# A change to a kernel

A Trainium2 kernel in raw Bass. Each change is traced through the code before it is run; then its result is given, and at the end why.

## The inputs

From the reference program:

~~~python
D_MODEL = 1024
BATCH = 1
SEQ = 256
DEPTH = 2
GRID_W = 64
CTX_LEN = 256
D_MIX = 1024
HEAD_DIM = 64
EPS = 1e-6
A_GROUPS = 4
A_WIDTH = A_GROUPS * HEAD_DIM
CHUNK = 128
B_HEADS = 8
B_KV_HEADS = 2
B_GROUP = B_HEADS // B_KV_HEADS
B_WIDTH = B_HEADS * HEAD_DIM
B_KV_WIDTH = B_KV_HEADS * HEAD_DIM
Q_BLOCK = 128
ATTN_SCALE = HEAD_DIM ** -0.5
ROPE_THETA = 10000.0
HALF_ROT = HEAD_DIM // 2
ROPE_FREQS = HALF_ROT // 2
C_HEADS = 4
C_WIDTH = C_HEADS * HEAD_DIM
M_CHUNK = 128
F_BIAS_LO = 3.0
F_BIAS_HI = 6.0
SPLIT_SIZES = (A_WIDTH, A_WIDTH, A_WIDTH,
               B_WIDTH, B_KV_WIDTH, B_KV_WIDTH, B_WIDTH,
               C_WIDTH, C_WIDTH, C_WIDTH, C_WIDTH, C_WIDTH, 4 * C_HEADS)
D_IN = 3 * A_WIDTH + 2 * B_WIDTH + 2 * B_KV_WIDTH + 5 * C_WIDTH + 4 * C_HEADS
N_MIXERS = 2
N_A_LAYERS = (DEPTH + 1) // 2
N_B_LAYERS = DEPTH // 2
ATTN_SCALE_2 = HEAD_DIM ** -0.5
A_DILATED = ((128, 1), (512, 4), (2048, 16))
A_N_GROUPS = 3
B_HEADS_2 = D_MODEL // HEAD_DIM
def setup_inputs(seed=0):
    out = dict(first_inputs(seed))
    for name, value in second_inputs(seed + 1).items():
        if name != "x":
            out[name + "_2"] = value
    return out
def setup_inputs(seed=0):
    import zlib
    import numpy as np
    out = dict(_drawn_inputs(seed))
    spreads = {}
    factors = {'b_ada': 4.506,
     'g_norm': 5.502,
     'b_s': 8.0,
     'g_q': 8.0,
     'g_k': 8.0,
     'g_head': 8.0,
     'norm_mix_2': 8.0,
     'norm_ffn_2': 4.813,
     'rel_bias_2': 4.696,
     'a_q_norm_2': 8.0,
     'a_k_norm_2': 8.0,
     'b_f_bias_2': 8.0,
     'b_q_norm_2': 8.0,
     'b_k_norm_2': 8.0,
     'router_group_b_2': 7.751,
     'router_expert_b_2': 8.0}
    for name, (base, spread) in spreads.items():
        noise = np.random.default_rng([zlib.crc32(name.encode()), seed]).standard_normal(out[name].shape)
        drawn = base * np.exp(spread * noise) if base else spread * noise
        out[name] = __import__('jax').numpy.asarray(drawn.astype(out[name].dtype))
    for name, factor in factors.items():
        out[name] = (out[name] * factor).astype(out[name].dtype)
    return out
~~~

## The kernel

This version passes the check below. Parts that the changes do not touch are left out, as marked.

~~~python
from contextlib import ExitStack
import numpy as np
import concourse.bass as bass
from concourse import mybir
F32 = mybir.dt.float32
F32R = mybir.dt.float32r
ALU = mybir.AluOpType
ACT = mybir.ActivationFunctionType
AX = mybir.AxisListType
D = 1024
KB = D // 128
T = 4
# ... lines 13 to 27 left out
PLACES = ((0,), (0, 1), (1,), (1,))
EXPERTS = [(s, e) for e in range(4) for s in (1, 0, 2, 3)]
MOE_UNITS = [(x, t) for x, (s, _) in enumerate(EXPERTS) for t in PLACES[s]]
MOE_ITEMS = [(0, 0), (0, 1)] + [it for x in range(1, N_EXP) for it in ((x, 0), (x, 1), (x - 1, 2))] + [(N_EXP - 1, 2)]
# ... lines 32 to 36 left out
K_ID, K_J, K_U, K_L, K_MU, K_ML, K_ONE, K_COS, K_SIN, K_W4, K_EPS, K_D1, K_D2, K_D3, K_H, K_SIDES, K_SUM = \
    0, 128, 256, 384, 512, 640, 768, 896, 1024, 1152, 1156, 1157, 1165, 1168, 1192, 1208, 1210
NK = 1230
HANKEL = 384
# ... lines 41 to 43 left out
MODS_DURING = ((0, 1, 2), (10, 11))
GROUPS = ([(2, 4, 0), (2, 4, 1), (0, 2, 0), (0, 2, 1)], [(2, 4, 0), (2, 4, 1)])
UNITS_BLOCK1 = 20
def max_steps(group):
    t0, blocks, _ = group
# ... lines 49 to 68 left out
    for n, (lo, hi) in enumerate(CHUNKS):
# ... lines 70 to 94 left out
def build(nc, A, out):
    es = ExitStack()
    with es:
        def sb(name, cols, rows=128):
# ... lines 99 to 101 left out
        X = sb("X", T * D).rearrange("p (t d) -> p t d", t=T)
# ... lines 103 to 125 left out
        ones_r = split("ones_r", 128, nc.sbuf_base)
        sb("ones_r_room", 128)
        K = sb("K", NK)
# ... lines 129 to 147 left out
        small = sb("small", 1000)
# ... lines 149 to 161 left out
        YP = split("YP", 2 * KB * 256, xt_at).rearrange("p (s k n) -> p s k n", s=2, k=KB)
        ps = es.enter_context(nc.psum_tensor("ps", [128, 4096], F32))[:, :]
        hankel = nc.dram_tensor("hankel", [2, 3, 48, HANKEL], F32).ap()
        def bank(b, lo=0, hi=512):
            return ps[:, b * 512 + lo:b * 512 + hi]
# ... lines 167 to 170 left out
        eps = K[:, K_EPS:K_EPS + 1]
        pos = [0]
        def sm(cols):
            pos[0] += cols
            assert pos[0] <= 1000, pos
            return small[:, pos[0] - cols:pos[0]]
        ss, rstd = sm(4), sm(4)
        hs, hr = sm(40), sm(40)
        LF, LI, BB, Z = sm(32), sm(32), sm(64), sm(32)
        ZA, MX, Mm, TM, MT, NMT = sm(32), sm(32), sm(40), sm(32), sm(32), sm(32)
        args = sm(128)
        decay2 = sm(8).rearrange("p (j d a) -> p j d a", j=2, d=2)
        decay, wk, inter, expm = (args[:, 32 * n:32 * n + 32] for n in range(4))
        den = sm(8)
        gtmp = sm(64)
        lnm, lnv = sm(16), sm(16)
        zmax = sm(1)[0:32, :]
        NM, RS = sm(16), sm(16)
# ... lines 189 to 194 stand in the diff
                sem[name] = es.enter_context(nc.semaphore(name))
            return sem[name]
        full = [S(f"slot_full_{i}") for i in range(RING)]
# ... lines 198 to 200 left out
        for name in ("const_in", "rows_in", "rows_late", "x_in", "oh_in", "chain_dve", "chain_act", "pe_freed", "dve_freed",
                     "vec_T", "vec_cols", "silu_e", "silu_done", "ada_sums", "ada_cols", "mods_done",
                     "sq_sum", "xs", "xs_T", "xt_act", "xt_dve", "proj", "evict", "a2d", "d2a", "p2d", "d2p",
                     "p2a", "a2p", "row_scores", "row_max", "row_sum", "row_log", "max_rows", "max_T", "shift_rows", "scores", "probs",
                     "pv", "o_used", "ones_in", "rounded", "gate_rows", "gate_rows_sb", "yT", "yT_act", "yT_dve", "outp", "hk_ps", "hk_sb", "hk_out", "hk_in",
# ... lines 206 to 214 left out
            def up(self, name, k=1):
                self.n[name] = self.n.get(name, 0) + k
                return self.n[name]
# ... lines 218 to 233 left out
        def dma_item(sp, n):
            it = flat[n]
            s = full[n % RING]
            if it[0] == "bwf":
                src = A["b_w_in_2"][0, :, 3072:3088].rearrange("(k p) n -> p k n", p=128)
                dst = slot(n)[:, 0:KB * 16].rearrange("p (k n) -> p k n", k=KB)
            else:
# ... lines 241 to 243 left out
                src = w[layer, half * 512:half * 512 + 512, lo:hi].rearrange("(k p) n -> p k n", p=128)
                dst = slot(n)[:, 0:4 * (hi - lo)].rearrange("p (k n) -> p k n", k=4)
            sp.dma_start(dst, src).then_inc(s, 16)
# ... lines 247 to 300 left out
        def conv_used(i, m):
            x, part = MOE_ITEMS[m]
# ... lines 303 to 311 left out
        def _(sp):
# ... lines 313 to 315 left out
            def load(dst, src):
                sp.dma_start(dst, src).then_inc(S(rows_sem), 16)
# ... lines 318 to 340 left out
            sp.dma_start(K, A["consts"]).then_inc(S("const_in"), 16)
            while n < len(flat):
# ... lines 343 to 352 left out
                _, layer, x, part = flat[n]
# ... lines 354 to 361 left out
                if part < 2:
                    d4 = slot(n).rearrange("p (k w n) -> p k w n", k=4, w=2)
                    for w, name in enumerate(("w_gate_2", "w_up_2")):
                        src = A[name][layer, bass.ds(expert, 1), 512 * part:512 * part + 512, :]
                        sp.dma_start(d4[:, :, w, :], src.rearrange("e (k p) n -> p (e k) n", p=128)).then_inc(done, 16)
                else:
                    src = A["w_down_2"][layer, bass.ds(expert, 1)]
                    sp.dma_start(slot(n).rearrange("p (k n) -> p k n", k=2),
                                 src.rearrange("e (k p) n -> p (e k) n", p=128)).then_inc(done, 16)
                n += 1
            for t in LAT:
                sp.wait_ge(S("x_tile"), X_MOE[1] - 3 + t)
                sp.dma_start(out[0, (t - 2) * 128:(t - 1) * 128, :], X[:, t, :]).then_inc(S("out_done"), 16)
            sp.wait_ge(S("out_done"), 32)
        DQT = Pf[:, 0:3072].rearrange("p (a n) -> p a n", a=12)
        DKT = Pf[:, 3072:6144].rearrange("p (a n) -> p a n", a=12)
        DV = Pf[:, 6144:12672].rearrange("p (t g n) -> p t g n", t=2, g=3)
# ... lines 379 to 383 left out
        CUM = Qf[:, 4992:5024].rearrange("p (t h) -> p t h", t=2)
# ... lines 385 to 399 left out
        def block_weights(kind, l, chunks, k, n):
            lo = chunks[n][1]
# ... lines 402 to 404 left out
        def win_block(q):
# ... lines 406 to 408 left out
            cols = slice((k % 4) * w, (k % 4) * w + w)
            return it, slot(it)[:, cols], WH[:, q % 4, 0:w], WL[:, it % RING, cols]
        def win_block_used(q):
            return ("win_used", 7 * (q // 8) + q % 8 + 1) if q % 8 < 7 else ("proj", T * (q // 8 + 1))
        jrev = rounded[:, 0:128]
        ident_r, causal, both = rounded[:, 0:128], [rounded[:, 128:256], rounded[:, 256:384]], rounded[:, 384:400]
        PB = [Ef[:, 0:1024], PTf[:, 0:1024]]
        SHIFT1 = [split(f"SHIFT1_{n}", 512, p_at + 4 * (2 * n * D_IN + AV)) for n in range(2)]
# ... lines 417 to 422 stand in the diff
            return (0, 2, 4, 6)[n % 4] if n < ahead else 6
        def row_steps(l):
            return [(g, t, a) for g, group in enumerate(GROUPS[l]) for t, a in max_steps(group)]
        def dilated_chunks(half):
            out_ = []
            for g in range(3):
                lo = g * 3072 + half * 512
                out_ += [("q", lo, DQT[:, 4 * g:4 * g + 4, :]), ("k", lo + 1024, DKT[:, 4 * g:4 * g + 4, :]),
                         ("v", lo + 2048, DV[:, :, g, 64:1088].rearrange("p t (h n) -> p t h n", h=8)[:, :, :, 0:64])]
            return out_
        def forget_chunks():
            return [(kind, 1024 * a + 512 * h, (FQT[:, 4 * h:4 * h + 4, :], FKT[:, 4 * h:4 * h + 4, :],
                                                 FV[:, :, h, 64:1088].rearrange("p t (h n) -> p t h n", h=8)[:, :, :, 0:64])[a])
                    for a, kind in enumerate("qkv") for h in range(2)]
        def pool_block2(pool):
            def ones_between(region, blocks):
                chain = region.rearrange("p (b n) -> p b n", b=blocks)
                nc.gpsimd.memset(chain[:, :, 0:1024].rearrange("p b (h n) -> p b h n", h=8)[:, :, :, 0:64], 1.0
                                 ).then_inc(S("ones_in"), 1)
                nc.gpsimd.memset(chain[:, :, 1024:1088], 1.0).then_inc(S("ones_in"), 1)
# ... lines 443 to 450 stand in the diff
            for v in range(6):
                table(0, v, HBH[:, v], hk_hi[v])
            for v in range(4):
                table(1, v, HBL[:, v], hk_lo[v])
            for v in range(24):
                pool.wait_ge(S("scores"), UNITS_BLOCK1 + v + 1)
# ... lines 457 to 462 left out
            nc.gpsimd.tensor_copy(rounded[:, 128:384], K[:, K_MU:K_MU + 256]).then_inc(S("rounded"), 1)
            nc.gpsimd.tensor_copy(both, K[:, K_H:K_H + 16]).then_inc(S("rounded"), 1)
        def act_block2(act, c, link, norm, transposed_rows, evict, from_dve, rstd_small, exponentials, row_sums, row_logs, gate_rows_out, s_):
            def split_x(n, half):
# ... lines 467 to 469 left out
                s_.activation(YP[:, 0, ks], XR[:, ks], ACT.Copy).then_inc(S("y_hi"), 1)
# ... lines 471 to 486 left out
            def qkv(item_kind, chunks, first, gain, beside=None):
                def high(n, k):
                    high_of(item_kind, chunks, first, n, k)
                def transposed(dst, col):
                    for t in range(2):
                        act.wait_ge(S("p2a"), c.up("p2a"))
                        s_.activation(dst[:, :, 128 * t:128 * t + 128],
                                      bank(4 + t).rearrange("p (a n) -> p a n", a=4), ACT.Identity,
                                      scale=G2[:, col:col + 1]).then_inc(S("a2p"), 1)
# ... lines 496 to 503 left out
                act.wait_ge(S("pv"), c.at("units"))
                before = None
                for n, (kind, _, dst) in enumerate(chunks):
# ... lines 507 to 517 left out
                    if kind != "v":
                        rstd_small(hr[:, 0:16], hs[:, 0:16], HD)
                    before = (dst, gain + (kind == "k")) if kind != "v" else None
                assert before is None
# ... lines 522 to 528 stand in the diff
                for p in range(8):
                    row_sums(p, 8, NM2, RS2, [(i, lo, hi, 16 * i + 2 * p + t) for i in range(2)
                                              for t, (lo, hi) in enumerate(((0, 128), (128, 384)))])
                row_logs(RS2)
                for p in range(8):
                    x = exponentials(p, 384)
                    for i in range(2):
                        for b, cols in enumerate((slice(0, 256), slice(256, 384))):
                            ins = s_.activation(PB2[:, p % 2, i, cols], x[:, i, cols], ACT.Exp,
                                                bias=CUM[:, b, 2 * p + i:2 * p + i + 1])
                    ins.then_inc(S("probs"), 1)
            def moe(i):
# ... lines 541 to 550 left out
                def exponential(n):
                    from_dve()
                    s_.activation(R[:, 48:48 + n], R[:, 48:48 + n], ACT.Exp).then_inc(S("a2d"), 1)
                def sorted_tokens(half):
                    for k in range(4 * half, 4 * half + 4, 2):
                        act.wait_ge(S("px"), 8 * i + k + 1)
                        s_.activation(XT[:, k, 0:256], bank(k, 0, 256), ACT.Identity, scale=A2[:, i, 1, k:k + 1],
                                      bias=M2[:, i, 24 + k:25 + k]).then_inc(S("px_act"), 1)
# ... lines 559 to 572 left out
                for x, (s, _) in enumerate(EXPERTS):
                    us = [(2 * (x % 2) + t, unit_moe(i, x, t)) for t in PLACES[s]]
# ... lines 575 to 596 left out
            act.wait_ge(S("pv"), c.at("units"))
# ... lines 598 to 600 left out
            def log_sigmoid():
                act.wait_ge(S("lf_abs"), 1)
                link(s_.activation(BB[:, 0:32], BB[:, 0:32], ACT.Exp, scale=-1.0))
                s_.activation(BB[:, 0:32], BB[:, 0:32], ACT.Ln, bias=ones[:, 0:1]).then_inc(S("lf_ln"), 1)
# ... lines 605 to 608 left out
        def dve_block2(dve, c, invert_rstd, link, to, tt, ts, from_act, from_pe, ada_ops, ada_cols, pending, mods, norm, row_max, split_max, columns_of, out_proj, v):
            def split_x(n, half):
                dve.wait_ge(S("y_hi"), 2 * n + half - 1)
                ks = slice(4 * half, 4 * half + 4)
                tt(YP[:, 1, ks], XR[:, ks], YP[:, 0, ks].bitcast(F32), ALU.subtract).then_inc(S("y_lo"), 1)
            def low_of(item_kind, chunks, first, n, k):
# ... lines 615 to 617 left out
                w, _ = block_weights(item_kind, 0, chunks, k, n)
# ... lines 619 to 674 left out
            def moe(i):
# ... lines 676 to 773 left out
                def gated(place, n):
                    cols = slice(512 * n, 512 * n + 512)
                    tt(YG[:, place, cols], bank(4 + 2 * place + n), GR[:, 0, cols], ALU.mult).then_inc(S("yg"), 1)
                for x, (s, e) in enumerate(EXPERTS):
                    us = [(t, 2 * (x % 2) + t, unit_moe(i, x, t)) for t in PLACES[s]]
                    for t, u, n in us:
                        dve.wait_ge(S("moe_exp"), n)
                        h_, col = Ef[:, 256 * u:256 * u + 256], 16 * t + 4 * s + e
# ... lines 782 to 803 left out
                for t in range(2):
                    for n in range(2):
                        dve.wait_ge(S("y_rows"), 4 * i + 2 * t + n + 1)
                        x = X[:, 2 + t, 512 * n:512 * n + 512]
                        ins = tt(x, x, bank(2 * t + n), ALU.add)
                        if n == 0:
                            link(ins)
                    to("x_tile", ins)
                    if i == 0:
# ... lines 813 to 822 stand in the diff
                    o, s = slice(64 * i, 64 * i + 64), slice(64 - 64 * i, 128 - 64 * i)
                    link(v.reciprocal(RINV2[o, :], b[s, 256 * i:256 * i + 256]))
                for i in range(2):
                    o = slice(64 * i, 64 * i + 64)
                    ins = tt(O[o, p, :], b[o, 256 * i:256 * i + 256], RINV2[o, :], ALU.mult)
                    if i == 0:
                        link(ins)
                to("o_used", ins)
# ... lines 831 to 855 stand in the diff
                    if half == 0 and u >= 8:
                        low_of("awin", dilated_chunks(1), 9, 0, u - 8)
                    c.up("pv")
                    next(ops, None)
                finals(4 * half + 3, bank(5))
                for _ in ops:
                    pass
                columns_of("ada2", 1, chunks[2], bank(6, 0, 8))
            def forget_attention():
                nm = NM2.rearrange("p (i q t) -> p q i t", i=2, t=2)
                for p in range(8):
                    row_step(p, 8, nm[:, p])
                dve.wait_ge(S("row_log"), c.up("row_log"))
                link(tt(NM2, NM2, RS2, ALU.subtract))
                split_max(NM2)
                dve.wait_ge(S("max_T"), c.up("max_T"))
                scores0 = UNITS_BLOCK1 + 24
                def shift_of(p):
                    if p >= 2:
                        dve.wait_ge(S("scores"), scores0 + p - 1)
                    at = K_D3 + 3 * p
                    tt(SHIFT2[:, p % 2].rearrange("p (c q) -> p c q", c=3), rows(bank(6, 0, 128), 3), bc(K[:, at:at + 3], 128), ALU.mult
                       ).then_inc(S("shift_rows"), 1)
                def out_of(p):
                    dve.wait_ge(S("pv"), c.at("pv"))
# ... lines 881 to 918 left out
        def pe_block2(pe, c, mm, tp, ada, norm_by_tile, unit, project, from_dve, head, max_rows_transposed, row_bank, gate_rows, out_proj, gate_sets):
            gate_sets[0] = 1
            def passes(dst, x, w, start, stop_):
                for n, (a, b) in enumerate(((0, 0), (0, 1), (1, 0))):
                    ins = mm(dst, x(a), w(b), start=(start and n == 0), stop=(stop_ and n == 2))
# ... lines 924 to 929 stand in the diff
                    for k in range(8):
                        q = 8 * (first + n) + k
                        if n == 0 and k % 4 == 0:
                            pe.wait_ge(S("y_lo"), 2 * x + k // 4 - 1)
# ... lines 934 to 940 stand in the diff
                        if k < 7:
                            ins.then_inc(S("b_used"), 1)
                        if k == 2 and n in beside:
                            beside[n]()
                        if k == 5 and before in ("q", "k"):
# ... lines 946 to 948 left out
                            for t in range(2):
                                for a in range(4):
                                    ins = tp(bank(4 + t, 128 * a, 128 * a + 128),
# ... lines 952 to 956 left out
                    before = chunks[n][0]
# ... lines 958 to 1069 left out
            def row_scores(q, k, idx, n, ahead, more, sums=False):
                b = row_bank(n, ahead, sums)
                for lo, hi, t in ((0, 128, 0), (128, 384, 1)):
                    for i in range(2):
                        mm(bank(b + i, lo, hi), q[head(i), idx, 128 * t:128 * t + 128], k[head(i), idx, 0:hi - lo],
                           start=(t == 0), stop=False)
                more(b).then_inc(S("row_scores"), 1)
            def transposed_scores(q, k, idx, u, p, more):
                for lo, hi, kb in ((0, 256, 0), (256, 384, 1)):
                    for i in range(2):
                        mm(bank(2 * (u % 2) + i, lo, hi), k[head(i), idx, 128 * kb:128 * kb + 128],
                           q[head(i), idx, 128 * kb:256], start=(kb == 0), stop=False)
                more(2 * (u % 2))
# ... lines 1083 to 1100 stand in the diff
                                ins = mm(bank(b + i, lo, lo + 128), hi[:, i, at:at + 128], jrev,
                                         start=False, stop=(lo == 256))
                        return ins
                    row_scores(DQT, DKT, 4 * g + p, u, 4, bias)
                def scores_of(u):
# ... lines 1106 to 1130 stand in the diff
                    if g == 0:
                        pe.wait_ge(S("shift_rows"), c.up("shift_rows"))
                    if u >= 2:
                        pe.wait_ge(S("probs"), probs0 + u - 1)
                    scores_of(u)
                    if g == 2 and p < 3:
# ... lines 1137 to 1143 stand in the diff
                        pe.wait_ge(S("shift_rows"), c.at("shift_rows") + 1)
                    if u + 4 < 12:
                        rows_of(u + 4)
                values_of(11)
# ... lines 1148 to 1150 left out
            def forget_attention():
                def rows_of(p):
                    def bias(b):
                        for i in range(2):
                            hot = both[:, 2 * p + i:2 * p + i + 1].to_broadcast([128, 128])
                            mm(bank(b + i, 0, 384), hot, NCUM, start=False, stop=False)
                            for lo in (0, 256):
                                ins = mm(bank(b + i, lo, lo + 128), ident_r, causal[0], start=False, stop=(lo == 256))
                        return ins
                    row_scores(FQT, FKT, p, p, 8, bias, True)
                def scores_of(p):
                    def bias(b):
                        for i in range(2):
                            for lo in (0, 256):
                                mm(bank(b + i, lo, lo + 128), ident_r, causal[1], start=False, stop=False)
                    transposed_scores(FQT, FKT, p, p, p, bias)
                def values_of(p):
                    pe.wait_ge(S("probs"), probs0 + p + 1)
# ... lines 1169 to 1176 left out
                    ins.then_inc(S("pv"), 1)
# ... lines 1178 to 1183 left out
                for p in range(8):
                    pe.wait_ge(S("shift_rows"), c.up("shift_rows"))
                    if p >= 2:
                        pe.wait_ge(S("probs"), probs0 + p - 1)
# ... lines 1188 to 1224 left out
        def bc(ap, *shape):
            return ap.unsqueeze(len(ap.shape)).to_broadcast(list(ap.shape) + [shape[0]])
        def rows(ap, n):
            return ap.unsqueeze(1).to_broadcast([ap.shape[0], n] + list(ap.shape[1:]))
# ... lines 1229 to 1245 left out
        def _(pool):
# ... lines 1247 to 1250 left out
            nc.gpsimd.tensor_copy(ones_r, ones).then_inc(S("rounded"), 1)
            pool.wait_ge(S("hk_sb"), 1)
            pool.dma_start(hankel.rearrange("a g c j -> c (a g) j"),
                           Qf[0:48, 0:6 * HANKEL].rearrange("c (g j) -> c g j", g=6)).then_inc(S("hk_out"), 16)
            pool.wait_ge(S("hk_out"), 16)
            chained = 1
            def high(q):
                nonlocal chained
                it, w, hi, _ = win_block(q)
# ... lines 1260 to 1267 left out
            for q in range(56):
# ... lines 1269 to 1271 left out
                _, w, hi, lo = win_block(q)
# ... lines 1273 to 1290 left out
        def _(act):
            c = Count()
            s_ = nc.scalar
            def link(ins):
                ins.then_inc(S("chain_act"), 1)
                act.wait_ge(S("chain_act"), c.up("chain_act"))
# ... lines 1297 to 1299 left out
            def load(dst, src):
                nonlocal n
                act.dma_start(dst, src).then_inc(S("vec_in"), 16)
                n += 1
            for name, at in (("c", VC), ("c_ctx", VCC), ("c_2", VC2), ("g_norm", VG), ("norm_mix_2", VNM),
                             ("norm_ffn_2", VNF), ("b_s", VBS)):
                src = A[name]
                if name == "b_s":
                    src = src.rearrange("l g p -> (l g) p")
                elif len(src.shape) == 1:
                    src = src.rearrange("(k p) -> k p", p=128)
                else:
                    src = src.rearrange("l (k p) -> (l k) p", p=128)
# ... lines 1313 to 1315 left out
            act.dma_start(Pf[0:33, 5000:5000 + 3 * HANKEL], A["bucket_onehot"]).then_inc(S("oh_in"), 16)
# ... lines 1317 to 1324 left out
            def first_rows():
# ... lines 1326 to 1328 left out
                s_.activation(rstd, ss, ACT.Sqrt, scale=1.0 / D, bias=eps).then_inc(S("a2d"), 1)
# ... lines 1330 to 1343 left out
            def twice_normalized_rows():
                roots_ready()
                for t in LAT:
                    y = XS[:, t - 2, :]
                    act.wait_ge(S("x_tile"), c.up("x_tile"))
                    s_.activation(XS[:, t, :], X[:, t, :], ACT.Square, accum_out=ss[:, t:t + 1]).then_inc(S("a2d"), 1)
# ... lines 1350 to 1389 left out
            def evict(dst, src):
                u = c.up("evict") - 1
                act.wait_ge(S("proj"), u + 1)
                s_.activation(dst, src(bank(u % 4)), ACT.Copy).then_inc(S("evict"), 1)
            def from_dve():
                act.wait_ge(S("d2a"), c.up("d2a"))
            def tanh(dst, src, scale=0.5):
                s_.activation(dst, src, ACT.Tanh, scale=scale).then_inc(S("a2d"), 1)
            def rstd_small(dst, src, n):
                from_dve()
                s_.activation(dst, src, ACT.Sqrt, scale=1.0 / n, bias=eps).then_inc(S("a2d"), 1)
# ... lines 1401 to 1409 left out
            def post(l, ci, L):
                if ci == 0:
                    from_dve()
                    link(s_.activation(BB[:, 0:32], BB[:, 0:32], ACT.Exp, scale=-1.0))
                    s_.activation(BB[:, 0:32], BB[:, 0:32], ACT.Ln, bias=ones[:, 0:1]).then_inc(S("a2d"), 1)
# ... lines 1415 to 1425 left out
            def exponentials(u, cols):
                n = c.up("units") - 1
                act.wait_ge(S("scores"), n + 1)
                if u >= 2:
                    act.wait_ge(S("pv"), n - 1)
                return ps[:, 1024 * (u % 2):1024 * (u % 2) + 1024].rearrange("p (i n) -> p i n", i=2)[:, :, 0:cols]
            def row_sums(n, ahead, nm, rs, parts):
                act.wait_ge(S("row_max"), c.up("row_max"))
# ... lines 1434 to 1442 left out
            def attention_block1(l, logs):
# ... lines 1444 to 1451 left out
                for n in range(8):
                    sums(n)
                    if n == 2:
                        from_dve()
                        s_.activation(args, args, ACT.Exp).then_inc(S("args_exp"), 1)
                row_logs(RS)
                for u in range(units):
                    s_.activation(PB[u % 2].rearrange("p (i n) -> p i n", i=2), exponentials(u, 512), ACT.Exp
                                  ).then_inc(S("probs"), 1)
# ... lines 1461 to 1464 left out
                    for q, h in logs[each * u:each * u + each]:
                        z = ZM[:, q, 128 * h:128 * h + 128]
                        s_.activation(z, z, ACT.Exp, bias=NMT[:, 4 * q + h:4 * q + h + 1]).then_inc(S("zm_exp"), 1)
# ... lines 1468 to 1515 left out
        def _(dve):
            c = Count()
            v = nc.vector
            def link(ins):
                ins.then_inc(S("chain_dve"), 1)
                dve.wait_ge(S("chain_dve"), c.up("chain_dve"))
            def to(name, ins):
                ins.then_inc(S(name), 1)
                dve.wait_ge(S(name), c.up(name))
            def tt(out_, a, b, op):
                return v.tensor_tensor(out_, a, b, op)
# ... lines 1527 to 1529 left out
            def from_act():
                dve.wait_ge(S("a2d"), c.up("a2d"))
            def from_pe():
# ... lines 1533 to 1538 stand in the diff
            dve.wait_ge(S("vec_T"), 1)
            link(v.tensor_copy(VA, bank(6, 0, NVA)))
            link(v.tensor_copy(VB, bank(6, 80, 128)))
            to("vec_cols", v.tensor_copy(VD, bank(6, 128, 224)))
# ... lines 1543 to 1546 left out
            def ada_ops(kind, l, ch):
                b_ = c.up("ada_dve") % 2
                sides = ((0, 0), (1, 8)) if kind == "ada" else ((0, 16),)
                for half in range(2):
# ... lines 1551 to 1553 left out
                    for kk in range(4):
                        k = half * 4 + kk
                        for s, col in sides:
# ... lines 1557 to 1572 left out
            def ada_cols():
                if pending:
                    kind, l, ch, a, b = pending.pop()
                    dve.wait_ge(S("ada_cols"), a + 1)
                    src = b.rearrange("p (s j) -> p s j", s=2)
# ... lines 1578 to 1736 left out
            def row_max(o, bank_, x):
                dve.wait_ge(S("row_scores"), c.up("row_scores"))
                y = ps[:, 512 * bank_:512 * bank_ + 1024].rearrange("p (i n) -> p i n", i=2)
                parts = x(y)
                for n, src in enumerate(parts):
                    ins = v.tensor_reduce(o[n], src, AX.X, ALU.max, negate=True)
                    if n + 1 < len(parts):
                        link(ins)
                to("row_max", ins)
            def split_max(nm):
                nm = nm.rearrange("p (i n) -> p i n", i=2)
                n = nm.shape[2]
                hi, lo = NH[:, :, 0:n], NH[:, :, n:2 * n]
                link(v.tensor_copy(hi.bitcast(F32R), nm))
                to("max_rows", tt(lo.bitcast(F32R), nm, hi, ALU.subtract))
# ... lines 1752 to 1754 left out
            def attention_block1(l, gate_exponents):
                groups, chunks, steps = GROUPS[l], MODS_DURING[l], row_steps(l)
                ops = (op for ch in chunks for op in ada_ops("ada2", 0, ch))
                done, u = 0, 0
                nm = NM.rearrange("p (i g t a) -> p g i t a", i=2, g=2, t=2)
                def step(n):
# ... lines 1761 to 1765 left out
                def shift_columns():
# ... lines 1767 to 1769 left out
                    dve.wait_ge(S("max_T"), c.up("max_T"))
                def shift(g):
                    at = K_D1 + 4 * (g % 2)
                    tt(SHIFT1[g % 2].rearrange("p (c q) -> p c q", c=4), rows(bank(5, 0, 128), 4), bc(K[:, at:at + 4], 128), ALU.mult
                       ).then_inc(S("shift_rows"), 1)
                def finals(g):
                    t0, _, kv = groups[g]
                    dve.wait_ge(S("pv"), c.at("pv"))
# ... lines 1778 to 1788 left out
                for g, (_, blocks, _) in enumerate(groups):
                    for kb in range(blocks):
# ... lines 1791 to 1801 left out
                        if u == 8:
                            dve.wait_ge(S("scores"), scores0 + 8)
# ... lines 1804 to 1838 left out
            def block1(l):
# ... lines 1840 to 1875 left out
                for g in range(4):
                    src = ps[:, 5 * 512 + g * 256:5 * 512 + g * 256 + 64 * n].rearrange("p (t d) -> p t d", t=n)
# ... lines 1878 to 1887 left out
                for q in range(8):
                    if q % 4 >= 2 or l == 0:
                        from_pe()
                        src = bank((4, 7)[q % 2]).rearrange("p (h s) -> p h s", h=4)
# ... lines 1892 to 2023 left out
        def _(pe):
            c = Count()
            mm = nc.tensor.matmul
            def tp(o, i):
                n = i.shape[0]
                return nc.tensor.transpose(o, i, ident[0:n, 0:n])
# ... lines 2030 to 2033 left out
            tp(bank(6, 128, 224), vrows[0:96, 256:384]).then_inc(S("vec_T"), 1)
# ... lines 2035 to 2109 left out
            def project_split(n):
                w = CHUNKS[n][1] - CHUNKS[n][0]
                us = [c.up("proj") - 1 for _ in range(T)]
                for k in range(KB):
                    q = 8 * n + k
                    _, _, hi, lo = win_block(q)
# ... lines 2116 to 2118 left out
                    for t in range(T):
                        if k == 0 and us[t] >= 4:
                            pe.wait_ge(S("evict"), us[t] - 3)
                        b, cols = bank(us[t] % 4, 0, w), slice(128 * t, 128 * t + 128)
# ... lines 2123 to 2131 left out
            def head(i):
                return slice(64 * i, 64 * i + 64)
            def max_rows_transposed(at):
                pe.wait_ge(S("max_rows"), c.up("max_rows"))
                tp(bank(at, 0, 128), NH.rearrange("p i n -> p (i n)")).then_inc(S("max_T"), 1)
            def row_bank(n, ahead, sums=False):
                total = c.up("row_scores") - 1
                summed = c.up("row_sum") - 1 if sums else 0
                if n == 3:
                    pe.wait_ge(S("row_max"), total - 2)
                elif n >= 4 and sums:
                    pe.wait_ge(S("row_sum"), summed if n >= ahead else summed - 3)
                elif n >= 4:
                    pe.wait_ge(S("row_max"), total)
                return row_banks(n, ahead)
            def attention_block1(l):
                groups, chunks = GROUPS[l], MODS_DURING[l]
                units = [(g, kb) for g, (_, blocks, _) in enumerate(groups) for kb in range(blocks)]
                steps = row_steps(l)
                def step(n):
                    g, t, a = steps[n]
                    t0, blocks, kv = groups[g]
# ... lines 2154 to 2159 left out
                    ins.then_inc(S("row_scores"), 1)
                def transposed_scores(u):
                    g, kb = units[u]
                    t0, _, kv = groups[g]
                    for i in range(2):
                        mm(bank(2 * (u % 2) + i), KT[head(i), kv, 128 * kb:128 * kb + 128],
                           QT[head(i), 2 * kv:2 * kv + 2, 128 * t0:128 * t0 + 256].rearrange("p a (t q) -> p t a q", t=2),
                           start=True, stop=False)
                    for i in range(2):
                        ins = mm(bank(2 * (u % 2) + i), ones_r[head(i), :], SHIFT1[g % 2][head(i), :], start=False, stop=True)
                    ins.then_inc(S("scores"), 1)
                def values(u):
                    g, kb = units[u]
                    _, blocks, kv = groups[g]
                    pe.wait_ge(S("probs"), probs0 + u + 1)
                    if kb == 0 and g > 0:
                        pe.wait_ge(S("o_used"), c.up("o_used"))
                    for i in range(2):
                        ins = mm(bank(4)[head(i), :], P[:, kb, BV + 64 * kv:BV + 64 * kv + 64], PB[u % 2][:, 512 * i:512 * i + 512],
                                 start=(kb == 0), stop=(kb == blocks - 1))
                    ins.then_inc(S("pv"), 1)
# ... lines 2181 to 2185 left out
                for u, (g, kb) in enumerate(units):
                    if kb == 0:
                        pe.wait_ge(S("shift_rows"), c.up("shift_rows"))
                    if u >= 2:
                        pe.wait_ge(S("probs"), probs0 + u - 1)
# ... lines 2191 to 2228 left out
            def mlstm(l):
# ... lines 2230 to 2234 left out
                def queries_by_keys(n):
                    cols, _, _, _, _ = tile_and_rows(n)
# ... lines 2237 to 2243 left out
                def transposed(n):
                    cols, _, q, d, j = tile_and_rows(n)
# ... lines 2246 to 2258 left out
                def numerators(n):
                    _, t, _, _, _ = tile_and_rows(n)
# ... lines 2261 to 2282 left out
            def block1(l):
# ... lines 2284 to 2328 left out
                tp(bank(7, 64, 192)[0:32, :], Z).then_inc(S("p2d"), 1)
# ... lines 2330 to 2379 left out
def constants():
# ... lines 2381 to 2390 left out
    for t in range(2):
        s = 128 * t + i
        for half, at in ((0, s // 64), (1, s % 64)):
            angle = at.astype(np.float32)[:, None] * freqs
            lo = K_COS + 64 * t + 32 * half
            k[:, lo:lo + 16] = k[:, lo + 16:lo + 32] = np.cos(angle)
            lo = K_SIN + 64 * t + 32 * half
            k[:, lo:lo + 16], k[:, lo + 16:lo + 32] = -np.sin(angle), np.sin(angle)
    k[:, K_W4:K_W4 + 4] = (4, 3, 2, 1)
    k[:, K_EPS] = EPS
    for j in range(4):
        k[32 * j:32 * j + 20, K_SUM:K_SUM + 20] = np.eye(20)
# ... lines 2403 to 2406 left out
    for i in (0, 64):
        for j in range(8):
            k[i + j, K_D1 + j] = k[i + 8 + j, K_D1 + j] = 1
        for block, t in enumerate((0, 1, 1)):
# ... lines 2411 to 2422 stand in the diff
         "g_head", "w_out", "g_final", "c_2", "w_ada_2", "b_ada_2", "norm_mix_2", "norm_ffn_2", "rel_bias_2",
         "a_w_in_2", "a_w_out_2", "a_q_norm_2", "a_k_norm_2", "b_w_in_2", "b_f_bias_2", "b_w_out_2",
         "b_q_norm_2", "b_k_norm_2", "router_group_w_2", "router_group_b_2", "router_expert_w_2",
         "router_expert_b_2", "w_gate_2", "w_up_2", "w_down_2"]
def kernel(**inputs):
    from concourse import bacc
    from concourse.bass_utils import run_bass_kernel_spmd
    arrays = {n: np.ascontiguousarray(inputs[n]) for n in NAMES}
    arrays["consts"], arrays["bucket_onehot"] = constants()
    nc = bacc.Bacc("TRN2", target_bir_lowering=False, num_devices=1)
    A = {n: nc.dram_tensor("in_" + n, a.shape, F32, kind="ExternalInput").ap() for n, a in arrays.items()}
# ... lines 2434 to 2437 left out
~~~

## The check

Each version is built for the chip and then run in the instruction-level simulator with its race detector on. The run must end, and the outputs must be finite and agree with the reference within bounds. A version can fail by a data race, a semaphore race, a deadlock, NaN or inf, wrong values, a read of memory that it has not written, or a refusal by the build. The simulator fills memory that was never written with NaN and refuses most reads of bytes that still belong to an earlier tile.

## Change 1, to the kernel above

~~~diff
--- before.py
+++ after.py
@@ -189,6 +189,7 @@
         warm = sm(1)
         NM2, RS2 = args[:, 0:32], args[:, 32:64]
         NH = sm(128).rearrange("p (i n) -> p i n", i=2)
+        DM = [sm(64), sm(64)]
         sem = {}
         def S(name):
             if name not in sem:
@@ -417,6 +418,10 @@
         PB2 = Ef.rearrange("p (u i n) -> p u i n", u=2, i=2)
         SHIFT2 = split("SHIFT2", 768, pt_at).rearrange("p (u n) -> p u n", u=2)
         RINV2 = acc[:, 0, 1, 0:256]
+        SHIFT3 = SHIFT2.rearrange("p u n -> p (u n)")[0:33, 0:512].rearrange("p (u n) -> p u n", u=2)
+        DILATED_MAX = [[z.rearrange("p (i n) -> p i n", i=2)[:, :, 2 * n:2 * n + 2] for n in range(4)] for z in DM]
+        def even_odd(ap):
+            return ap.rearrange("p (n a) -> p a n", a=2)
         def values_and_ones(chain, h, i):
             return chain[:, 128 * h:128 * h + 128] if i else chain[:, 128 * h + 64:128 * h + 192]
         def row_banks(n, ahead):
@@ -443,8 +448,9 @@
             def table(part, v, dst, sem_):
                 pair, g = v // 3, v % 3
                 base = hankel[part, g, 16 * g + 2 * pair:16 * g + 2 * pair + 2, :]
-                src = bass.AP(tensor=base.tensor, offset=base.offset, ap=[[1, 128], [HANKEL, 2], [1, 256]])
-                pool.dma_start(dst, src.bitcast(F32R)).then_inc(sem_, 16)
+                cols = 256 if g == 0 else 128
+                src = bass.AP(tensor=base.tensor, offset=base.offset, ap=[[1, 128], [HANKEL, 2], [1, cols]])
+                pool.dma_start(dst[:, :, 0:cols], src.bitcast(F32R)).then_inc(sem_, 16)
             pool.wait_ge(S("x_tile"), X_BLOCK1)
             nc.gpsimd.tensor_copy(jrev, K[:, K_J:K_J + 128]).then_inc(S("rounded"), 1)
             ones_between(Pf[:, 6144:12672], 6)
@@ -522,7 +528,8 @@
             def dilated_attention(half):
                 c.up("row_max", 12)
                 for u in range(12):
-                    s_.activation(PB2[:, u % 2], exponentials(u, 384), ACT.Exp).then_inc(S("probs"), 1)
+                    cols = 384 if u % 3 == 0 else 256
+                    s_.activation(PB2[:, u % 2, :, 0:cols], exponentials(u, cols), ACT.Exp).then_inc(S("probs"), 1)
                     if half == 0 and u >= 8:
                         high_of("awin", dilated_chunks(1), 9, 0, u - 8)
             def forget_attention():
@@ -813,10 +820,16 @@
                         invert_rstd([2 + t])
             def row_step(n, ahead, nm):
                 row_max([nm[:, :, 0], nm[:, :, 1]], row_banks(n, ahead), lambda y: [y[:, :, 0:128], y[:, :, 128:384]])
-            def shift(p, at=6):
+            def dilated_row_step(u):
+                nm = DILATED_MAX[u // 3 % 2][u % 3]
+                if u % 3 == 0:
+                    row_step(u, 4, nm)
+                else:
+                    row_max([nm], row_banks(u, 4), lambda y: [y[:, :, 0:256].rearrange("p i (t n) -> p i t n", t=2)])
+            def dilated_shift(p, at):
                 dve.wait_ge(S("max_T"), c.up("max_T"))
-                tt(SHIFT2[:, p % 2].rearrange("p (c q) -> p c q", c=3), rows(bank(at, 0, 128), 3), bc(K[:, K_D2:K_D2 + 3], 128), ALU.mult
-                   ).then_inc(S("shift_rows"), 1)
+                v.tensor_reduce(SHIFT3[:, p % 2], bank(at)[0:33, :].rearrange("p (x q) -> p q x", x=2), AX.X, ALU.min
+                                ).then_inc(S("shift_rows"), 1)
             def finals(p, b):
                 dve.wait_ge(S("pv"), c.at("pv"))
                 for i in range(2):
@@ -831,25 +844,24 @@
             def dilated_attention(half):
                 chunks = range(6 * half + 3, 6 * half + 6)
                 ops = (op for ch in chunks for op in ada_ops("ada2", 1, ch))
-                nm = NM[:, 0:12].rearrange("p (g i t) -> p g i t", g=3, i=2)
-                def maxima():
-                    link(v.tensor_reduce(den[:, 0:4], NM[:, 0:12].rearrange("p (g j) -> p j g", g=3), AX.X, ALU.min))
-                    split_max(den[:, 0:4])
+                def maxima(p):
+                    nm = DILATED_MAX[p % 2]
+                    to("max_rows", tt(nm[3], nm[1], nm[2], ALU.min))
                 for n in range(3):
-                    row_step(n, 4, nm[:, n])
-                maxima()
-                row_step(3, 4, nm[:, 0])
-                shift(0, 4)
+                    dilated_row_step(n)
+                maxima(0)
+                dilated_row_step(3)
+                dilated_shift(0, 4)
                 ada_cols()
                 for u in range(12):
                     p, g = u // 3, u % 3
                     if g == 2 and p < 3:
                         if p > 0:
                             columns_of("ada2", 1, chunks[p - 1], bank(5 - p % 2, 0, 8))
-                        maxima()
-                        shift(p + 1)
+                        maxima(p + 1)
+                        dilated_shift(p + 1, 6)
                     if u + 4 < 12:
-                        row_step(u + 4, 4, nm[:, (u + 4) % 3])
+                        dilated_row_step(u + 4)
                     next(ops, None)
                     if g == 0 and p > 0:
                         finals(4 * half + p - 1, bank(4 + (p - 1) % 2))
@@ -924,6 +936,10 @@
                 return ins
             def qkv(item_kind, chunks, first, x, mod=False, beside={}):
                 before = None
+                tokens = [[YP[:, :, :, 128 * t:128 * t + 128] for t in range(2)] for _ in chunks]
+                if item_kind == "awin":
+                    for n in range(3, 9):
+                        tokens[n] = [YP[:, :, :, t:256:2] for t in range(2)]
                 for n in range(len(chunks)):
                     us = [c.up("proj") - 1 for _ in range(2)]
                     pe.wait_ge(S("evict"), us[1] - 3)
@@ -934,7 +950,7 @@
                         pe.wait_ge(S("b_lo"), q + 1)
                         b = block_slot(q)
                         for t in range(2):
-                            ins = passes(bank(us[t] % 4), lambda s: YP[:, s, k, 128 * t:128 * t + 128],
+                            ins = passes(bank(us[t] % 4), lambda s: tokens[n][t][:, s, k],
                                          lambda s: b[:, s], k == 0, k == 7)
                             if k == 7:
                                 ins.then_inc(S("proj"), 1)
@@ -1083,18 +1099,23 @@
                 for i in range(2):
                     ins = mm(bank(2 * (u % 2) + i, 0, 384), ones_r[head(i), :], SHIFT2[head(i), p % 2], start=False, stop=True)
                 ins.then_inc(S("scores"), 1)
-            def values(chain, heads, u, b, start, stop):
-                for i, h in enumerate(heads):
-                    for kb, (lo, hi) in enumerate(((0, 256), (256, 384))):
-                        ins = mm(b[:, 256 * i + 128 * kb:256 * i + 256], values_and_ones(chain(kb), h, i),
-                                 PB2[:, u % 2, i, lo:hi], start=(start and i == 0 and kb == 0),
-                                 stop=(stop and i == 1 and kb == 1))
-                ins.then_inc(S("pv"), 1)
             def dilated_attention(half):
                 def rows_of(u):
                     v, p, g = 12 * half + u, u // 3, u % 3
                     hi = HBH[:, v % 6]
                     pe.wait_ge(hk_hi[v % 6], 16 * (v // 6 + 1))
+                    if g > 0:
+                        b = row_bank(u, 4)
+                        for t in range(2):
+                            for i in range(2):
+                                at = slice(128 * t, 128 * t + 128)
+                                mm(bank(b + i)[:, at], DQT[head(i), 4 * g + p, at], DKT[head(i), 4 * g + p, at],
+                                   start=(t == 0), stop=False)
+                        for i in range(2):
+                            ins = mm(bank(b + i, 0, 256).rearrange("p (t n) -> p t n", t=2), hi[:, i, 0:128], rows(jrev, 2),
+                                     start=False, stop=True)
+                        ins.then_inc(S("row_scores"), 1)
+                        return
                     def bias(b):
                         for i in range(2):
                             for (lo, at) in ((0, 0), (128, 128), (256, 0)):
@@ -1106,25 +1127,61 @@
                     v, p, g = 12 * half + u, u // 3, u % 3
                     hi, lo = HBH[:, v % 6], HBL[:, v % 4]
                     pe.wait_ge(hk_lo[v % 4], 16 * (v // 4 + 1))
-                    def bias(b):
+                    b, shift = 2 * (u % 2), SHIFT3[:, p % 2]
+                    blocks = ((0, 256, 0, 0), (256, 384, 1, 128)) if g == 0 else ((0, 128, 0, 0), (128, 256, 1, 128))
+                    for lo_, hi_, kb, at in blocks:
                         for i in range(2):
-                            for part in (hi, lo):
+                            mm(bank(b + i, lo_, hi_), DKT[head(i), 4 * g + p, 128 * kb:128 * kb + 128],
+                               DQT[head(i), 4 * g + p, at:at + hi_ - lo_], start=(kb == 0), stop=False)
+                    for i in range(2):
+                        for part in (hi, lo):
+                            if g == 0:
                                 mm(bank(b + i, 0, 256), jrev, part[:, i, 0:256], start=False, stop=False)
                                 mm(bank(b + i, 256, 384), jrev, part[:, i, 0:128], start=False, stop=False)
-                    transposed_scores(DQT, DKT, 4 * g + p, u, p, bias)
+                            else:
+                                mm(bank(b + i, 0, 256).rearrange("p (t n) -> p t n", t=2), jrev, rows(part[:, i, 0:128], 2),
+                                   start=False, stop=False)
+                    for i in range(2):
+                        one, m = ones_r[32 * i:32 * i + 1, :], shift[32 * i:32 * i + 1, :]
+                        if g == 0:
+                            mm(bank(b + i, 0, 256), one, m, start=False, stop=False)
+                            ins = mm(bank(b + i, 256, 384), one, m[:, 128:256], start=False, stop=True)
+                        else:
+                            ins = mm(bank(b + i, 0, 256).rearrange("p (a n) -> p a n", a=2), one, even_odd(m),
+                                     start=False, stop=True)
+                    ins.then_inc(S("scores"), 1)
                 def values_of(u):
                     p, g = u // 3, u % 3
                     pe.wait_ge(S("probs"), probs0 + u + 1)
                     if g == 0 and p >= 2:
                         pe.wait_ge(S("o_used"), used0 + p - 1)
-                    values(lambda kb: DV[:, kb, g], (2 * p, 2 * p + 1), u, bank(4 + p % 2), g == 0, g == 2)
+                    b = bank(4 + p % 2)
+                    for i, h in enumerate((2 * p, 2 * p + 1)):
+                        o = b[:, 256 * i:256 * i + 256]
+                        for kb in range(2):
+                            weights = values_and_ones(DV[:, kb, g], h, i)
+                            if g == 0:
+                                lo, hi = ((0, 256), (256, 384))[kb]
+                                ins = mm(o[:, 128 * kb:256], weights, PB2[:, u % 2, i, lo:hi], start=(i == 0 and kb == 0), stop=False)
+                            else:
+                                ins = mm(even_odd(o)[:, kb], weights, PB2[:, u % 2, i, 128 * kb:128 * kb + 128],
+                                         start=False, stop=(g == 2 and i == 1 and kb == 1))
+                    ins.then_inc(S("pv"), 1)
                 probs0 = c.up("probs", 12) - 12
                 used0 = c.up("o_used", 4) - 4
                 pe.wait_ge(S("rounded"), 2)
                 pe.wait_ge(S("ones_in"), 2)
+                def maxima_transposed(p, at):
+                    pe.wait_ge(S("max_rows"), c.up("max_rows"))
+                    for n, o in ((0, lambda t: bank(at, 128 * t, 128 * t + 128)[0:33, :]),
+                                 (3, lambda t: even_odd(bank(at, 256, 512)[0:33, :])[:, t])):
+                        for t in range(2):
+                            col = 2 * n + t
+                            ins = tp(o(t), DM[p % 2][:, col:col + 33])
+                    ins.then_inc(S("max_T"), 1)
                 for u in range(4):
                     rows_of(u)
-                max_rows_transposed(4)
+                maxima_transposed(0, 4)
                 ada(1, bank(5, 0, 8))
                 for u in range(12):
                     p, g = u // 3, u % 3
@@ -1137,7 +1194,7 @@
                         if p > 0:
                             pe.wait_ge(S("o_used"), used0 + p)
                             ada(1, bank(5 - p % 2, 0, 8))
-                        max_rows_transposed(6)
+                        maxima_transposed(p + 1, 6)
                     if u > 0:
                         values_of(u - 1)
                     if g == 2 and p < 3:
@@ -1533,6 +1590,8 @@
                 dve.wait_ge(S("p2d"), c.up("p2d"))
             link(v.memset(hs, 1.0))
             link(v.memset(NH, 0.0))
+            for z in DM:
+                link(v.memset(z, 0.0))
             link(v.memset(RWf[:, 2 * KB * 20:2 * KB * 20 + 16], 0.0))
             link(v.memset(silu_c, 0.0))
             dve.wait_ge(S("const_in"), 16)
@@ -2411,12 +2470,13 @@
             k[i + t, K_D2 + block] = k[i + 2 + t, K_D2 + block] = 1
             for pair in range(8):
                 k[i + 2 * pair + t, K_D3 + 3 * pair + block] = k[i + 16 + 2 * pair + t, K_D3 + 3 * pair + block] = 1
-    dist = np.arange(HANKEL) - 127
-    far = np.log(np.maximum(dist, 1).astype(np.float32) / np.float32(16)) / np.float32(np.log(128.0)) * np.float32(16)
-    bucket = np.where(dist < 16, np.maximum(dist, 0), np.minimum(16 + far.astype(np.int32), 31))
     hot = np.zeros((33, 3 * HANKEL), np.float32)
     for g, (window, dil) in enumerate(DILATION):
-        sees = (dist >= 0) & (dist <= window) & (dist % dil == 0)
+        step = np.arange(HANKEL) - 127
+        dist = step if g == 0 else 2 * step
+        far = np.log(np.maximum(dist, 1).astype(np.float32) / np.float32(16)) / np.float32(np.log(128.0)) * np.float32(16)
+        bucket = np.where(dist < 16, np.maximum(dist, 0), np.minimum(16 + far.astype(np.int32), 31))
+        sees = (dist >= 0) & (dist <= window) & (dist % dil == 0) & ((g == 0) | (step < 128))
         hot[np.where(sees, bucket, 32), g * HANKEL + np.arange(HANKEL)] = 1
     return k, hot
 NAMES = ["x", "c", "ctx", "c_ctx", "w_ada", "b_ada", "g_norm", "w_in", "w_s", "b_s", "g_q", "g_k", "b_gates",
~~~

### Trace

1. Hunks, in order.
 - `DM = [sm(64), sm(64)]`: 128 new columns of `small`.
 - `SHIFT3`, `DILATED_MAX`, `even_odd`: views of `SHIFT2` (33 rows, 512 columns) and of `DM`, and a stride-2 view.
 - `table`: 128 columns per head when g > 0.
 - ACT: exponentials of 256 columns when g > 0.
 - DVE: `dilated_row_step`, `dilated_shift`, `maxima(p)`; semaphores `row_max`, `max_rows`, `max_T`, `shift_rows`.
 - PE `qkv`: `tokens` takes every second token for "awin" chunks 3 to 8.
 - PE dilated: `values` is removed; rows, scores and values are rewritten; `maxima_transposed` fills banks 4 and 6.
 - `memset` of `DM`; one-hot tables built from `2 * step`.

2. Space in `small`. 8 + 80 = 88; LF, LI, BB, Z add 160 (248); ZA to NMT add 200 (448); args 128 (576); decay2 8, den 8, gtmp 64 (656); lnm and lnv 32, zmax 1, NM and RS 32 (721); warm 1, NH 128 (850); DM 128 gives 978. `assert pos[0] <= 1000` holds for the printed calls.

3. Token order. `dilated_chunks` lists q, k, v per group, so chunks 3..8 are groups 1 and 2. `YP[:, :, :, t:256:2]` has 128 tokens for t=0 (0..254) and for t=1 (1..255). Index `[:, s, k]` yields [128,128], as before, as the stationary operand. Partition n of tile t is token 2n+t for Q, K and V alike. Dilations other than 1 must be even for this; the inputs give 4 and 16, so opposite parities were always masked. Dropping cross-tile blocks loses nothing.

4. Bias table. Element (p, c) is Hankel entry p+c, whose step is p+c-127. For rows, `hi[:, i, 0:128]` against `jrev` gives entry 127-n+m, step m-n: query minus key. For scores, `jrev` against `part` gives 127-m+n, step n-m, again query minus key. With 128 columns, the largest entry is 254, step 127, distance 254. The new mask `dist = 2 * step` matches. Does a 4-slot `HBL` mix groups with stale columns? Yes, slot v%4 changes group, but g > 0 reads only `0:128` and g == 0 loads 256, so no stale column is used.

5. Row scores, u=1. `row_bank` is called once and `row_scores` rises once, as in the shared function. In bank b+i, t=0 has start, clearing the bank's bits; t=1 overwrites columns 128..255; the bias then adds to 256 columns. DVE reads `y[:, :, 0:256]` as [128,2,2,128] and writes [128,2,2] of `DM`. Shapes agree. `row_max` ends in `to`, so it waits for completion.

6. Maxima. `nm[3]` takes the min of the negated maxima of groups 1 and 2, after both `row_max` waits, so the same-engine read-after-write is covered by semaphore. At u=2, `maxima(1)` needs rows 3,4,5: row 3 came before the loop, 4 at u=0, 5 at u=1. At u=8, rows 9,10,11 were done before it, 11 at u=7. The count is 4 `max_rows` and 4 `max_T` per half on both sides, as before.

7. Transposes. Columns col..col+32 with col 0,1,6,7 stay under 40 of 64; row 0 is head 0, row 32 is head 1. Could the rows between hold unwritten bytes? `link(v.memset(z, 0.0))` closes that. The four outputs cover columns 0..127, 128..255, and even and odd of 256..511, so `bank(at)[0:33, :]` is fully written. Strided output is fp32; the Trainium skill's PSUM page puts the two-slot trouble only on 1- or 2-byte transposes. The increment sits on the last transpose, and matmuls complete in order.

8. Overwriting `DM`. Row 6 (pair 2) writes `DM[0]` at u=2, after `dilated_shift(1)` waited for the second `max_T`; pair 0's transposes came earlier in PE order. Row 3 touches `DM[1]` only. Ordered.

9. Banks. The first transposes take all of bank 4, which row 2 used (4,5); `max_rows` follows its `row_max`. `values_of(0)` writes bank 4 only after the g == 0 wait on `shift_rows`. At u=2, bank 6 was last row 5's, read before `max_rows`; `rows_of(6)` waits for `c.at("shift_rows") + 1`, so DVE has finished reading bank 6. The wider use of these banks meets the same fences.

10. Shift. `dilated_shift` reduces [33,256,2] over the innermost dim with min into an F32R view; one PSUM input, SBUF output. Both halves of the input are in natural token order, since `even_odd` put token 2n+t at 2n+t. The hi/lo split is gone: does rounding hurt? The same stored shift enters all three groups, numerator and denominator, so it cancels. Slot (p+1)%2 was last read by the scores of pair p-1; `max_T` lies after those in PE order. The view spans 512 of `SHIFT2`'s 768 columns.

11. Scores, u=0: columns 0..255 and 256..383; shift `m` and `m[:, 128:256]`. u=1: 128-wide blocks, and `even_odd(m)` gives m[2n+a], matching the permuted queries. K=1 operands start at partitions 0 and 32, legal tile rows. Do different row tiles share a bank? Head 0 goes to bank b, head 1 to b+1, and full-array bias matmuls precede both. `ones_r` is filled on all partitions.

12. Values. g == 0, i=0, kb=0 clears the bank and writes 0..255; kb=1 adds to 128..255; i=1 overwrites 256..511. Groups 1 and 2 add through `even_odd(o)[:, kb]`, returning to natural order. Probabilities read stay within 256 columns, which ACT wrote. `pv` rises once. Stride-2 PSUM writes: the skill's PSUM page calls them slow, not illegal; whether the builder restricts F32R patterns, such as the stride-2 F32R reads, the Trainium skill does not say.

13. Removed names. `shift` and `values` have no printed later call: forget attention defines `shift_of` and increments `pv` itself, though part of its body is left out. `SHIFT2`, `split_max` and `max_rows_transposed` remain.

14. Weighing. No fault was found in order, indices or counts. The riskiest new access is the full-width use of bank 6, closed by the `shift_rows` wait before `rows_of(u + 4)`. The residual risk is a build rule on strided F32R operands or on a min reduction to F32R. The forecast is a pass.

Verdict before the run: it passes the check (chance of passing: 77 in 100).

### Result

The version passed the check. It also gave the right result on a Trainium2 chip.

## Why change 1 passed

A near version failed with a data race:

~~~text
RaceCondition: Single-core race (core 0)
WRITE(small) without proper synchronization with prior op READ(small) which is PE instruction #2356, but this WRITE is only synchronized with PE instructions through #2355.
Prior Instruction I-9778 :  PE Matmult wait:S[max_rows]>=4 out=[dt.float32@ps_set+2048:[[4096, 33], [1, 128]]] in=[dt.float32@K_set:[[1230, 128], [1, 128]], dt.float32@small_set+850:[[1000, 128], [1, 33]]] start_tensor_calc=True stop_tensor_calc=True is_transpose=True tile_size=(128, 64) tile_position=(0, 0) 
[cut]
~~~

From that version to this one:

~~~diff
--- before.py
+++ after.py
@@ -190,5 +190,5 @@
         NM2, RS2 = args[:, 0:32], args[:, 32:64]
         NH = sm(128).rearrange("p (i n) -> p i n", i=2)
-        DM = sm(64)
+        DM = [sm(64), sm(64)]
         sem = {}
         def S(name):
@@ -420,6 +420,5 @@
         RINV2 = acc[:, 0, 1, 0:256]
         SHIFT3 = SHIFT2.rearrange("p u n -> p (u n)")[0:33, 0:512].rearrange("p (u n) -> p u n", u=2)
-        DILATED_MAX = [[DM.rearrange("p (i n) -> p i n", i=2)[:, :, 8 * u + 2 * n:8 * u + 2 * n + 2] for n in range(4)]
-                       for u in range(2)]
+        DILATED_MAX = [[z.rearrange("p (i n) -> p i n", i=2)[:, :, 2 * n:2 * n + 2] for n in range(4)] for z in DM]
         def even_odd(ap):
             return ap.rearrange("p (n a) -> p a n", a=2)
@@ -1178,6 +1177,6 @@
                                  (3, lambda t: even_odd(bank(at, 256, 512)[0:33, :])[:, t])):
                         for t in range(2):
-                            col = 8 * (p % 2) + 2 * n + t
-                            ins = tp(o(t), DM[:, col:col + 33])
+                            col = 2 * n + t
+                            ins = tp(o(t), DM[p % 2][:, col:col + 33])
                     ins.then_inc(S("max_T"), 1)
                 for u in range(4):
@@ -1592,5 +1591,6 @@
             link(v.memset(hs, 1.0))
             link(v.memset(NH, 0.0))
-            link(v.memset(DM, 0.0))
+            for z in DM:
+                link(v.memset(z, 0.0))
             link(v.memset(RWf[:, 2 * KB * 20:2 * KB * 20 + 16], 0.0))
             link(v.memset(silu_c, 0.0))
~~~

The place that could most easily break is the 33-column window of `tp(o(t), DM[p % 2][:, col:col + 33])`, because it reads far more than the two maxima it needs. For pair 0 the windows cover columns 0 to 39. On DVE, `maxima(0)` is followed by `dilated_row_step(3)` before `dilated_shift(0, 4)` waits on `max_T`. Row 3 waits only for its own `row_scores`, which PE issues before the transposes.

Here row 3 writes `DM[1]`, which those transposes do not read. Row 6, the next writer of `DM[0]`, comes after two `max_T` waits.

The near version kept both pairs in one 64-column `DM`, pair 1 starting at column 8. Row 3 then wrote columns 8, 9, 40 and 41, and the first transpose read columns 0 to 32. The message's read fits: `small_set+850` with 33 columns is `DM` from its first column (722 + 128 = 850), and `ps_set+2048` is bank 4. The writer is not named; likely it is row 3's `tensor_reduce`, ordered only through #2355. The deciding rule, from the message, is that a write needs synchronization with a prior PE read.

Only rows 0 and 32 feed the scores, so the overlap likely would not alter values. The near version on a chip: not run.

The trace in hindsight. The forecast was right. Step 8 decided it: "Row 3 touches `DM[1]` only", with row 6 held behind `max_T`. Step 2's sum of 850 before `DM` agrees with the address in the message. Step 14 called bank 6 the riskiest access, while the near version broke on the `DM` windows; step 8 had already closed that place, though without saying that the windows span both pairs' columns in a shared buffer. The pass settles the doubts in steps 12 and 14 about strided F32R operands and a min reduction into F32R: the build accepted them, and the chip run was right. Step 13 rested partly on left-out lines of forget attention.

To carry over. When a transpose reads a wide window to pick up a few columns of a double-buffered scratch, check every column of the window against writes that run before the wait on the transpose, not only the columns whose results are used.
